# A change to a kernel

A Trainium2 kernel in raw Bass. Each change is traced through the code before it is run; then its result is given, and at the end why.

## The inputs

From the reference program:

~~~python
D_MODEL = 1024
BATCH = 1
SEQ = 512
DEPTH = 1
HEAD_DIM = 64
FOX_HEADS = 8
FOX_WIDTH = FOX_HEADS * HEAD_DIM
DIFF_HEADS = 4
DIFF_QK_DIM = 64
DIFF_V_DIM = 2 * DIFF_QK_DIM
DIFF_WIDTH = DIFF_HEADS * DIFF_V_DIM
MIX_WIDTH = FOX_WIDTH + DIFF_WIDTH
D_FF = ((8 * D_MODEL + 767) // 768) * 256
BLOCK_Q = 128
EPS = 1e-6
NEG_INF = -1e30
SPLIT_SIZES = (
    FOX_WIDTH,
    FOX_WIDTH,
    FOX_WIDTH,
    FOX_HEADS,
    2 * DIFF_HEADS * DIFF_QK_DIM,
    2 * DIFF_HEADS * DIFF_QK_DIM,
    DIFF_WIDTH,
)
IN_WIDTH = sum(SPLIT_SIZES)
GRID_W = 64
NA_HEADS = 8
NA_HEAD_DIM = 64
D_ATTN = NA_HEADS * NA_HEAD_DIM
NA_KH = 8
NA_KW = 16
Q_BLOCK_W = 16
K_BLOCK_W = 2 * NA_KW
N_COL_BLOCKS = GRID_W // Q_BLOCK_W
CONV_CH = 512
CONV_K = 31
D_FF_2 = 2816
FFN_CONV_K = 3
D_IN = 3 * D_ATTN + 2 * CONV_CH + 2 * D_MODEL
NEG = -1e30
_drawn_inputs = setup_inputs
def setup_inputs(seed=0):
    out = dict(first_inputs(seed))
    for name, value in second_inputs(seed + 1).items():
        if name != "x":
            out[name + "_2"] = value
    return out
def setup_inputs(seed=0):
    import zlib
    import numpy as np
    out = dict(_drawn_inputs(seed))
    spreads = {}
    factors = {'lambda_k1': 2.77,
     'lambda_q2': 2.911,
     'diff_norm_g': 4.305,
     'ffn_norm_g': 3.79,
     'b_in_2': 7.908,
     'rpb_2': 7.176,
     'conv_dw_b_2': 8.0,
     'conv_ln_g_2': 2.676,
     'conv_ln_b_2': 21.683,
     'ffn_dw_b_2': 7.623}
    for name, (base, spread) in spreads.items():
        noise = np.random.default_rng([zlib.crc32(name.encode()), seed]).standard_normal(out[name].shape)
        drawn = base * np.exp(spread * noise) if base else spread * noise
        out[name] = __import__('jax').numpy.asarray(drawn.astype(out[name].dtype))
    for name, factor in factors.items():
        out[name] = (out[name] * factor).astype(out[name].dtype)
    return out
~~~

## The kernel

This version passes the check below. Parts that the changes do not touch are left out, as marked.

~~~python
from contextlib import ExitStack
import numpy as np
import concourse.bass as bass
from concourse import mybir
F32 = mybir.dt.float32
F32R = mybir.dt.float32r
BF16 = mybir.dt.bfloat16
I32 = mybir.dt.int32
ALU = mybir.AluOpType
ACT = mybir.ActivationFunctionType
AX = mybir.AxisListType.X
P = 128
S = 512
D = 1024
KD = D // P
TC = S // P
FF = 2816
KF = FF // P
HD = 64
# ... lines 20 to 25 left out
ROWS = S // GRID
RH, CW = 8, 16
RPR, RPC = 2 * RH - 1, 2 * CW - 1
TAPS = 31
WIN = 48
def plan_units():
    u = []
    v = lambda m, c0: [(m, 4 * k, 4, c0 + 256 * h, 256) for h in range(2) for k in range(2)]
# ... lines 34 to 42 stand in the diff
    for j in range(1, 4):
        u += col("w_in", DQ + P * j) + col("w_in", DK + P * j)
# ... lines 45 to 47 left out
    marks = {"ffn1": len(u)}
# ... lines 49 to 53 left out
    NQ, NK, NV, CA, CB, GA, GB = 0, 512, 1024, 1536, 2048, 2560, 3584
# ... lines 55 to 63 stand in the diff
    for c in range(KD):
        u += col("w_in_2", GA + P * c)
# ... lines 66 to 82 left out
    at, loads, n = {}, [], 0
    for name, rows in VECS:
        at[name] = n
# ... lines 86 to 92 left out
def program(nc, d):
    units, marks = plan_units()
# ... lines 95 to 98 left out
    def at(name, off, shape, dt):
        return nc.alloc_sbuf_tensor_at(name, shape, dt, offset=base + off)
    XH = at("XH", 0, [P, KD, S], F32R)
    XL = at("XL", 16384, [P, KD, S], F32R)
# ... lines 103 to 109 left out
    R = at("R", 98432, [P, S], F32)
    RP = at("RP", 100480, [P, S], F32)
# ... lines 112 to 123 left out
    BIG = 125952
# ... lines 125 to 128 left out
        return dict(V=at("V" + tag, o, [P, TC, 8, 2, HD], F32R), VH=at("VH" + tag, o, [P, TC, S], F32R), VL=at("VL" + tag, o + 8192, [P, TC, S], F32R),
                    QA=at("QA" + tag, o + 16384, [P, 2, S], F32R), QB=at("QB" + tag, o + 20480, [P, 2, S], F32R),
                    KA=at("KA" + tag, o + 24576, [P, 2, S], F32R), KB=at("KB" + tag, o + 28672, [P, 2, S], F32R),
                    PTH=at("PTH" + tag, o + 32768, [P, TC, S], F32R), PTL=at("PTL" + tag, o + 40960, [P, TC, S], F32R))
    M1 = heads_memory("1", BIG + 32768)
# ... lines 134 to 146 left out
    Z = at("Z", 120576, [P, 4, TC * 8], F32)
    LAMV = at("LAMV", 121088, [P, 4, HD], F32)
# ... lines 149 to 155 stand in the diff
    BNR = at("BNR", BIG + 70144, [P, ROWS, 8, WIN], F32)
    UW = 544
    UO = 16
    U = at("U", BIG + 28672, [P, 4, UW], F32)
    M2 = heads_memory("2", BIG + 37376)
# ... lines 161 to 173 left out
    VEC = tiny("VEC", [P, n_vec], F32)
# ... lines 175 to 179 left out
    RT = tiny("RT", [P, TC], F32)
    LAM = tiny("LAM", [P, 8], F32)
    GG = tiny("GG", [P, 8], F32)
# ... lines 183 to 187 left out
    BT = tiny("BT", [P, 1], F32)
# ... lines 189 to 194 left out
    scratch = nc.dram_tensor("rpb_shifted", [N_SHIFT, 8 * RPR, WIN], F32, kind="Internal").ap()
    Y = [SQ[:, 0, :], SQ[:, 1, :], R[:, :], SS[:, 0, :]]
    RN2 = SS[:, 1, :]
    PS = ctx.enter_context(nc.psum_tensor("PS", [P, 8, S], F32))
    ACC, SCO, TRB, OB = 0, 2, 4, 6
    CZ = [[PS[:, SCO + 2 * j + v, :] for v in range(2)] for j in range(2)]
    Y_EARLY = [PS[:, TRB + c, :] for c in range(2)]
# ... lines 202 to 216 stand in the diff
        homes = [Y_EARLY[c] for t, c in early[:-2]] + [Y[c] for t, c in early[-2:] + during]
        homes += [Y_LATE[c] for t, c in late[:-2]] + [Y[c] for t, c in late[-2:]]
        return taps, homes, len(early), len(early) + len(during)
    def vcol(name, c, n=1):
        return VEC[:, vec_at[name] + c:vec_at[name] + c + n]
    sems = {}
    def sem(name):
        sems[name] = ctx.enter_context(nc.semaphore(name))
        return sems[name]
    x_in = [sem(f"x_in{t}") for t in range(TC)]
# ... lines 227 to 231 left out
    rpb_negated = sem("rpb_negated")
# ... lines 233 to 239 stand in the diff
    w_used = sem("w_used")
# ... lines 241 to 244 left out
    part_ready = sem("part_ready")
    acc_free = sem("acc_free")
    prod = sem("prod")
    act_done = sem("act_done")
    low_done = sem("low_done")
# ... lines 250 to 255 left out
    rstd_tokens = sem("rstd_tokens")
    rms_out = sem("rms_out")
    r_ready = sem("r_ready")
    rt_ps = sem("rt_ps")
    rt_ready = sem("rt_ready")
# ... lines 261 to 298 left out
    o_sum = sem("o_sum")
# ... lines 300 to 322 left out
    def grid3(ap, order):
        a, b = (GRID // 8, ROWS) if order == "perm" else (ROWS, GRID // 8)
# ... lines 325 to 349 stand in the diff
    for name in TL:
        H0[name], L0[name] = h, l
        h += per[name][0]
        l += per[name][1]
    def src_of(spec):
        m, k0, nk, c0, nc_ = spec
# ... lines 356 to 367 left out
    FAM = {"fox": dict(mem=M1, fill="foxf", v="v1", s0=0, t0=0, o0=0, o1=0, h0=0),
           "diff": dict(mem=M1, fill="difff", v="v2", s0=32, t0=32, o0=8, h0=8),
           "na": dict(mem=M2, fill="naf", v="v3", s0=64, t0=48, o0=12, o1=8, h0=16)}
    N_SCORES = 32
    LAST_STEP = N_SCORES + 4
    def fill_plan(kind):
        items = []
# ... lines 375 to 407 stand in the diff
        return range(n * i // k, n * (i + 1) // k)
# ... lines 409 to 420 left out
    def o_temp(kind):
        return OTN if kind == "na" else ODR[:, 0, :]
    def pair_index(kind, hd):
        return hd if kind == "diff" else hd // 2
    def half_rows(e):
        return slice(e * HD, e * HD + HD)
# ... lines 427 to 434 stand in the diff
        row, o = (64 + head // 2 if kind == "diff" else head), (1 - e) * HD
        return FAM[kind]["mem"]["KB"][o:o + 2, e, :].bitcast(F32), CR[row:row + 33:32, :].bitcast(F32)
    def heads_in(kind, head):
        return 16 * {"fox": 3 * (head // 2 + 1), "diff": 12 + 3 * (head // 2 + 1), "na": 24 + 2 * (head // 2 + 1)}[kind]
    HEAD_STEPS = {"fox": {5: [("fox", 2)], 8: [("fox", 3)], 13: [("fox", 4)], 16: [("fox", 5)], 21: [("fox", 6)],
                          24: [("fox", 7)], 30: [("diff", 0)], 32: [("diff", 1)]},
                  "diff": {5: [("diff", 2)], 8: [("diff", 3)], 12: [("diff", 4)], 16: [("diff", 5)], 20: [("diff", 6)],
# ... lines 442 to 456 stand in the diff
        sc, _, _ = family(kind)
        hd, half, qb = sc[i]
# ... lines 459 to 463 left out
    def slot_free(kind, i):
        t0 = FAM[kind]["t0"]
        if kind == "diff":
            hd, half, qb = family(kind)[0][i]
# ... lines 468 to 472 left out
    def _(sp):
        def load(n, s, src, width=UNIT, ncols=P):
# ... lines 475 to 518 left out
        sp.dma_start(by_query, shifted).then_inc(rpb_out, 16)
        for head in range(2):
            head_rows("fox", head)
        load_units(6, marks["ffn1"])
        def looped(lo, count, mats):
            with sp.Fori(0, count) as i:
                for s, (m, off, step) in enumerate(mats):
# ... lines 526 to 532 stand in the diff
                off = gq * 8 * 8 * RPR * WIN + (RH - 1 - qr) * 8 * WIN
                src = bass.AP(tensor=scratch.tensor, offset=off,
                              ap=[[8 * RPR * WIN, 8], [1, ROWS * 8 * WIN]])
                q0 = gq * 64 + qr * 8
                sp.dma_start(BNR[q0:q0 + 8, :, :, :].rearrange("p r h c -> p (r h c)"), src).then_inc(bias_in, 16)
        sp.wait_ge(rpb_out, 16)
# ... lines 539 to 556 left out
        def step(ins, wait=True):
# ... lines 558 to 563 left out
        step(pool.affine_select(out=IDF[:, :], in_=IDF[:, :], compare_op=ALU.not_equal, fill=1.0, base=0,
                                pattern=[[-1, P]], channel_multiplier=1))
# ... lines 566 to 571 left out
        step(pool.affine_select(out=STG[:, :], in_=STG[:, :], compare_op=ALU.is_gt, fill=1.0, base=384,
                                pattern=[[-1, 896]], channel_multiplier=1))
        step(pool.memset(CAUSAL[:, :], 0.0))
        step(pool.affine_select(out=CAUSAL[:, :], in_=CAUSAL[:, :], compare_op=ALU.is_ge, fill=-NEG, base=S - P,
                                pattern=[[-1, S]], channel_multiplier=1))
# ... lines 577 to 605 left out
    def _(pe):
# ... lines 607 to 613 left out
        def fm_chunks(n, s, bank, k0, ks, bh, bl, start, stop, ncols=P, c0=0):
# ... lines 615 to 619 left out
        def fm_tile(n, s, a, bh=XH, bl=XL, bank=None):
            pe.wait_ge(w_lo, 4 * n + s + 1)
            need_acc(a)
            bank = s % 2 if bank is None else bank
            fm_chunks(n, s, bank, 0, range(KD), bh, bl, True, True).then_inc(w_used, 1)
# ... lines 625 to 634 left out
        def v_tile(name, i):
            half, t, a = i // TC, i % TC, TL[name] + i
            v_chunks(UN[name] + 2 * half, t, a, range(KD))
# ... lines 638 to 651 left out
        def norm_sum(ss, which=0):
# ... lines 653 to 714 left out
        v_tile("v1", 0)
        pe.wait_ge(fl_row, 1)
# ... lines 717 to 723 stand in the diff
            for i, part in enumerate((LFH, LFL)):
# ... lines 725 to 732 stand in the diff
            mem, s0, t0, o0 = f["mem"], f["s0"], f["t0"], f["o0"]
            def scores(i):
                hd, half, qb = sc[i]
# ... lines 736 to 765 left out
            def pv_half(hd, half):
                g = o0 + hd
# ... lines 768 to 773 stand in the diff
                                                    for qb in (2 * half, 2 * half + 1))]
# ... lines 775 to 778 left out
                ins.then_inc(pv_ready if half else pv_first, 1)
            def pv(hd):
                g = o0 + hd
# ... lines 782 to 788 stand in the diff
                for n, kc in enumerate(range(4)):
# ... lines 790 to 810 left out
            for i in range(LAST_STEP + 1):
# ... lines 812 to 814 left out
                    outputs(i)
# ... lines 816 to 825 stand in the diff
                    if i == it["s0"]:
# ... lines 827 to 838 left out
                    if i == it["s1"]:
                        ins.then_inc(w_used if it["ends"] else part_ready, 1)
                if i < n:
                    outputs(i)
# ... lines 843 to 849 stand in the diff
            pe.wait_ge(o_free, 8 + k + 1)
        def half_units(name, bh, bl, k0=0, hook=None, chunk_ready=None):
# ... lines 852 to 903 left out
            fm_tile(u // 4, u % 4, TL["cab"] + (i - 2 if i < 4 else i), bank=early_bank(i) if i < 4 else None)
        for i in range(2):
            u = UN["na0"] + i
# ... lines 907 to 913 stand in the diff
            for s in range(4):
                fm_tile(i + UN["gates_a"] // 4, s, 4 * i + s + TL["gates_a"])
# ... lines 916 to 929 left out
            fm_tile(u // 4, u % 4, TL["out2"] + (c if c > 3 else c - 2), MH2, ML2)
# ... lines 931 to 974 left out
    def _(act):
# ... lines 976 to 981 left out
        def hi_next(u):
            if u + 4 < NU:
                hi_part(u // 4 + 1, u % 4, units[u + 4][2] * units[u + 4][4])
# ... lines 985 to 989 left out
        def tile_t(a, n=S):
            return T[:, a % 4, 4:4 + n]
# ... lines 992 to 999 left out
        for c in range(KD):
            act.wait_ge(part_ready, c + 1)
            act.activation(XH[:, c, :], PS[:, init_bank(c), :], ACT.Copy, scale=vcol("mix_norm_g", c)).then_inc(act_done, 1)
# ... lines 1003 to 1006 left out
        act.activation(WFH[:, :, :], WFR[:, :, :], ACT.Copy).then_inc(wf_split, 1)
        act.wait_ge(sq_tokens, TC)
# ... lines 1009 to 1025 stand in the diff
            aq, ak = head_tiles(kind, head)
            act.wait_ge(acc_free, ak + 1)
            if kind != "na" and f["h0"] + head >= 2 or kind == "na" and head >= 2:
                act.wait_ge(sc_ready, f["s0"] + 4 * (head - 1))
                act.wait_ge(head_in[e], heads_in(kind, head) - 16 * (2 if kind == "na" else 3))
            for name, a, bias in (("QA", aq, B8[r, head // 2:head // 2 + 1]), ("KA", ak, vcol("b_in_2", 4 + head // 2)[r, :])):
                if kind == "na":
                    ins = act.activation(f["mem"][name][r, e, :], tile_t(a)[r, :], ACT.Identity, bias=bias)
                else:
                    ins = act.activation(f["mem"][name][r, e, :], tile_t(a)[r, :], ACT.Copy)
# ... lines 1036 to 1039 left out
        def gate_logs(i):
            if i == 1:
                act.wait_ge(fl_step, 2)
                act.activation(LAM[:, 2:4], LAM[:, 0:2], ACT.Exp).then_inc(fl_act, 1)
                act.wait_ge(fl_step, 8)
# ... lines 1045 to 1061 stand in the diff
            act.activation(SG[:, gate_place(c), :], tile_t(a), ACT.Identity,
                           bias=vcol("b_in_2", 28 + c)).then_inc(act_done, 1)
        def diff_hi(hd):
            act.wait_ge(od_scaled, hd + 1)
            act.activation(MH[:, 4 + hd, :], ODN[:, hd, :], ACT.Copy, scale=GD[:, 0:1]).then_inc(oh_done, 1)
# ... lines 1067 to 1071 left out
            act.activation(M1["VH"][:, i, 0:256], tile_t(a, 256), ACT.Copy).then_inc(act_done, 1)
            if i < 2:
                hi_next(UN["v2"] + i)
        def attention(kind):
            f = FAM[kind]
            sc, tr, ready_after = family(kind)
            mem, s0, t0, o0 = f["mem"], f["s0"], f["t0"], f["o0"]
            n = len(sc)
# ... lines 1080 to 1095 stand in the diff
                    act.wait_ge(pv_ready, o0 + hd + 1)
                    act.activation(o_temp(kind)[own, :], PS[other, OB + (o0 + hd) % 2, :], ACT.Copy).then_inc(o_half, 1)
# ... lines 1098 to 1155 left out
                if kind == "diff" and i == LAST_STEP:
                    act.wait_ge(od_ps, 4)
                    act.activation(OF[3], PS[:, OB + (o0 + 3) % 2, :], ACT.Ln, bias=BT[:, 0:1],
                                   scale=1.0 / P).then_inc(od_r, 1)
                    act.wait_ge(od_r, 7)
                    act.activation(OF[3], OF[3], ACT.Exp, scale=-0.5).then_inc(od_r, 1)
# ... lines 1162 to 1171 stand in the diff
        attention("diff")
# ... lines 1173 to 1180 left out
        residual_tiles("out1", "ffn_norm_g", 0, lambda c: [UN["out1"] + c // 2] if c % 2 else [])
# ... lines 1182 to 1223 left out
        act.activation(RN2, RN2, ACT.Exp, scale=-0.5).then_inc(r_ready, 1)
        act.activation(R[:, :], R[:, :], ACT.Exp, scale=-0.5).then_inc(r_ready, 1)
        for i in range(8):
# ... lines 1227 to 1229 left out
            act.activation(tile_t(a), tile_t(a), func,
                           bias=vcol("b_in_2", (12 if i % 2 == 0 else 16) + i // 2)).then_inc(act_done, 1)
            hi_next(UN["cab"] + i)
        for i in range(2):
            head_part("na", i)
            hi_next(UN["na0"] + i)
        def bias_columns(r):
# ... lines 1237 to 1243 stand in the diff
            act.wait_ge(act_done, H0["gates_b"] + c + 1)
            act.activation(SG[:, gate_place(c), :], SG[:, gate_place(c), :], ACT.Sigmoid).then_inc(gate_ready, 1)
        with act.Fori(0, 2) as i:
            for s in range(4):
                hi_part(i + UN["gates_a"] // 4 + 1, s)
                act.wait_ge(acc_free, 4 * i + s + TL["gates_a"] + 1)
                act.activation(SG[:, bass.ds(4 * i + s, 1), :], T[:, s, 4:4 + S], ACT.Sigmoid,
                               bias=VEC[:, bass.ds(4 * i + s + vec_at["b_in_2"] + 20, 1)]).then_inc(act_done, 1)
# ... lines 1252 to 1275 left out
            act.activation(MH2[:, c, :], tile_t(TL["conv_out"] + c), ACT.Copy).then_inc(act_done, 1)
        residual_tiles("out2", "norm2_g_2", 28, lambda c: [UN["out2"] + c])
# ... lines 1278 to 1326 left out
    def _(dve):
# ... lines 1328 to 1332 left out
        def tile_t(a, n=S):
            return T[:, a % 4, 4:4 + n]
        def ps(a, n=S):
            return PS[:, ACC + a % 2, 0:n]
# ... lines 1337 to 1359 left out
        def slots_drained(name):
            dve.wait_ge(act_done, H0[name])
            dve.wait_ge(low_done, L0[name])
# ... lines 1363 to 1380 left out
        def add_square(k, i, which=0, slot=0, total=None, squares=SQ):
# ... lines 1382 to 1397 left out
            tile_ready("init", c)
# ... lines 1399 to 1421 left out
        dve.reciprocal(RT[:, :], RT[:, :]).then_inc(rstd_tokens, 1)
# ... lines 1423 to 1425 left out
        dve.tensor_tensor(WFL[:, :, :], WFR[:, :, :], WFH[:, :, :].bitcast(F32), ALU.subtract).then_inc(wf_split, 1)
        def rt_copy(k):
# ... lines 1428 to 1461 stand in the diff
            qk_scale(TL[name] + i, i, r)
# ... lines 1463 to 1533 left out
        dve.tensor_tensor(FLR[0:8, :], PS[0:8, TRB, :], R[0:8, :], ALU.mult).then_inc(fl_row, 1)
        dve.wait_ge(vec_t, 2)
        dve.tensor_copy(VEC[:, 8:], PS[:, OB, 8:n_vec]).then_inc(vec_ready, 1)
        dve.wait_ge(vec_ready, 2)
# ... lines 1538 to 1544 stand in the diff
        dve.wait_ge(rpb_out, 16)
        def fill_take(it, kind, r):
            what, i, a = it["what"], it["idx"], it["a"]
            if what == "qk":
                if it["ends"]:
                    dve.wait_ge(w_used, it["unit"] + 1)
                heads_drained(a)
# ... lines 1552 to 1558 stand in the diff
            elif what == "gb":
                gate_take(i)
            else:
                if it["ends"]:
                    dve.wait_ge(w_used, it["unit"] + 1)
# ... lines 1564 to 1591 left out
        def attention(kind, r, behind=None, before_fills=None):
            f = FAM[kind]
# ... lines 1594 to 1601 stand in the diff
                    g = s0 + i
# ... lines 1603 to 1605 left out
                    src = PS[:, SCO + g % 2, 0:w]
# ... lines 1607 to 1610 left out
                    first = 2 * 8 * ROWS if qb == 0 else 0
# ... lines 1612 to 1659 left out
                if kind != "diff" and i - 5 in ready_after and ready_after[i - 5] % 4 == 3:
                    hd = ready_after[i - 5] // 4
# ... lines 1662 to 1668 stand in the diff
                        dve.tensor_tensor(ML[rr, hd // 2, :], bank[rr, :], MH[rr, hd // 2, :].bitcast(F32),
                                          ALU.subtract).then_inc(o_free, 1)
                    else:
                        dve.tensor_tensor(grid3(NAL[rr, hd // 2, :], "natural"), natural_of(bank[rr, :]),
                                          grid3(NAH[rr, hd // 2, :].bitcast(F32), "natural"),
                                          ALU.subtract).then_inc(o_free, 1)
# ... lines 1675 to 1687 stand in the diff
            step(dve.tensor_copy(QC[:, :], QI[:, 1:2]))
# ... lines 1689 to 1691 left out
        mask_steps = [
# ... lines 1693 to 1697 left out
            lambda: step(dve.tensor_scalar(MKS[:, 2, :], MKS[:, 0, :], float(CW - 1), None, ALU.is_le)),
# ... lines 1699 to 1705 stand in the diff
        def residual(name, gain, sq0):
            for c in range(KD + 1):
                if c < KD:
                    tile_ready(name, c)
                    dve.tensor_tensor(X[:, c, :], PS[:, out_tile_bank(name, c), :], X[:, c, :], ALU.add).then_inc(acc_free, 1)
# ... lines 1711 to 1744 left out
                tile_ready("down1", c)
                dve.tensor_tensor(X[:, c, :], ps(TL["down1"] + c), X[:, c, :], ALU.add).then_inc(acc_free, 1)
# ... lines 1747 to 1749 left out
                dve.tensor_tensor(XL[:, k, :], tile_t(TL["down1"] + k), XH[:, k, :].bitcast(F32),
                                  ALU.subtract).then_inc(low_done, 1)
# ... lines 1752 to 1759 left out
        taps, homes, n_early, n_during = tap_plan()
        n_taps = [0]
        def conv_taps(n, limit=len(taps)):
            for k in range(n_taps[0], min(n_taps[0] + n, limit)):
                n_taps[0] += 1
                t, c = taps[k]
                src = U[:, c, UO - TAPS // 2 + t:UO - TAPS // 2 + t + S]
                w = vcol("conv_dw_w_2", 4 * t + c)
                if t == 0:
                    dve.wait_ge(low_done, L0["cab"] + c + 1)
# ... lines 1770 to 1776 stand in the diff
                    dve.wait_ge(conv_done, before + 1)
                    dve.scalar_tensor_tensor(out=homes[k], in0=src, scalar=w, in1=homes[before], op0=ALU.mult,
                                             op1=ALU.add).then_inc(conv_done, 1)
        slots_drained("cab")
# ... lines 1781 to 1785 left out
                tile_ready("cab", i)
# ... lines 1787 to 1801 left out
        slots_drained("na0")
        for i in range(2):
            qk_take("na0", i, RP[:, :])
            if i == 0:
                conv_taps(5, n_early)
# ... lines 1807 to 1819 stand in the diff
            dve.wait_ge(act_done, H0["gates_a"] + i - 3)
# ... lines 1821 to 1831 left out
            tile_ready("na_out", c)
            if c == 0:
                dve.wait_ge(act_done, H0["na_out"])
            dve.tensor_tensor(SG[:, c, :], PS[:, out_tile_bank("na_out", c), :], SG[:, c, :], ALU.mult).then_inc(acc_free, 1)
# ... lines 1836 to 1860 left out
                tile_ready("conv_out", c)
# ... lines 1862 to 1865 left out
                dve.tensor_tensor(tile_t(a), PS[:, out_tile_bank("conv_out", c), :], SG[:, gate_place(c), :],
                                  ALU.mult).then_inc(acc_free, 1)
# ... lines 1868 to 1963 left out
~~~

## The check

Each version is built for the chip and then run in the instruction-level simulator with its race detector on. The run must end, and the outputs must be finite and agree with the reference within bounds. A version can fail by a data race, a semaphore race, a deadlock, NaN or inf, wrong values, a read of memory that it has not written, or a refusal by the build. The simulator fills memory that was never written with NaN and refuses most reads of bytes that still belong to an earlier tile. The race detector takes semaphore waits and drains, with what follows from them, as order. Queue order serves between TensorE's matmuls and transposes, except in the row-tile case below; on another engine it does not order a compute instruction's write after an earlier compute instruction's read, whatever the distance. It also counts as data races, when nothing orders them, two engines on one PSUM bank and 32-partition quadrant, reads included; two matmuls from different row tiles of one tiling mode into one bank and quadrant; and two Pool instructions in which different Q7 cores both read or both write the same 16 partitions, the cores being counted from each operand's start partition. A wait on an engine's compute instruction covers its earlier compute instructions. Most reads of SBUF or PSUM bytes last written under another tensor's name are refused, padding included.

## Change 1, to the kernel above

~~~diff
--- before.py
+++ after.py
@@ -34,9 +34,12 @@
     col = lambda m, c0: [(m, 0, 8, c0, 128)]
     FOX_Q, FOX_K, FOX_V, DQ, DK, DV = 0, 512, 1024, 1544, 2056, 2568
     u += col("w_in", FOX_Q) + col("w_in", FOX_K)
-    u += v("w_in", FOX_V)
+    u += v("w_in", FOX_V)[:2]
     for j in range(1, 4):
-        u += col("w_in", FOX_Q + P * j) + col("w_in", FOX_K + P * j)
+        u += col("w_in", FOX_Q + P * j)
+        if j == 3:
+            u += v("w_in", FOX_V)[2:]
+        u += col("w_in", FOX_K + P * j)
     u += col("w_in", DQ) + col("w_in", DK)
     u += v("w_in", DV)[:2]
     out_a = [("w_out", 0, 4, 256 * c, 256) for c in range(4)]
@@ -55,9 +58,12 @@
     for j in range(4):
         u += col("w_in_2", CA + P * j) + col("w_in_2", CB + P * j)
     for j in range(4):
-        u += col("w_in_2", NQ + P * j) + col("w_in_2", NK + P * j)
+        u += col("w_in_2", NQ + P * j)
+        if j == 3:
+            u += v("w_in_2", NV)[2:]
+        u += col("w_in_2", NK + P * j)
         if j == 0:
-            u += v("w_in_2", NV)
+            u += v("w_in_2", NV)[:2]
     marks["gates"] = len(u)
     for c in range(KD):
         u += col("w_in_2", GB + P * c)
@@ -149,7 +155,6 @@
     MKS = at("MKS", 100480, [P, 3, S], F32)
     FLR = at("FLR", 122112, [P, S], F32)
     KC = at("KC", 106624, [P, S], F32)
-    BVB = at("BVB", BIG + 82432, [P, S], F32)
     NAH = at("NAH", BIG, [P, 4, S], F32R)
     NAL = at("NAL", BIG + 8192, [P, 4, S], F32R)
     BN = at("BN", BIG + 16384, [P, 8, WIN * ROWS], F32)
@@ -202,15 +207,14 @@
     Y_LATE = [PS[:, OB + c % 2, :] if c < 2 else PS[:, SCO + c - 2, :] for c in range(4)]
     def tap_plan():
         early = [(t, 0) for t in range(6)]
-        for t in range(21):
+        for t in range(17):
             early += [(t, 1), (t + 6, 0)]
         during = []
-        for t in range(4):
-            during += [(t + 21, 1), (t, 2), (t + 27, 0), (t, 3)]
-        for t in range(4, 10):
-            during += [(t + 21, 1), (t, 2), (t, 3)]
-        for t in range(10, 12):
-            during += [(t, 2), (t, 3)]
+        for t in range(8):
+            during += [(t + 17, 1), (t, 2), (t + 23, 0), (t, 3)]
+        for t in range(8, 12):
+            during += [(t + 17, 1), (t, 2), (t, 3)]
+        during += [(29, 1), (30, 1)]
         late = [(t, c) for t in range(12, TAPS) for c in (2, 3)]
         taps = early + during + late
         assert sorted(taps) == [(t, c) for t in range(TAPS) for c in range(4)]
@@ -233,7 +237,6 @@
     rpb_out = sem("rpb_out")
     bias_in = sem("bias_in")
     bias_ready = sem("bias_ready")
-    bv_in = sem("bv_in")
     w_landed = [sem(f"w_landed{i}") for i in range(2)]
     w_hi = sem("w_hi")
     w_lo = sem("w_lo")
@@ -325,25 +328,25 @@
         return ap.rearrange("p (a b c) -> p a b c", a=a, b=b)
     TL = {}
     n_tile = 0
-    for name, n in [("init", 8), ("fox0", 2), ("v1", 8), ("foxf", 8), ("v2", 4), ("difff", 18), ("out1", 8),
-                    ("ffn1", 44), ("down1", 8), ("cab", 8), ("na0", 2), ("v3", 8), ("naf", 6), ("gates_b", 8),
+    for name, n in [("init", 8), ("fox0", 2), ("v1", 4), ("foxf", 12), ("v2", 4), ("difff", 18), ("out1", 8),
+                    ("ffn1", 44), ("down1", 8), ("cab", 8), ("na0", 2), ("v3", 4), ("naf", 10), ("gates_b", 8),
                     ("gates_a", 8),
                     ("na_out", 8), ("conv_out", 8), ("out2", 8), ("ffn2", 44), ("down2", 8)]:
         TL[name] = n_tile
         n_tile += n
-    UN = {"fox0": 0, "v1": 2, "foxf": 6, "v2": 14, "difff": 16, "out1": 28, "ffn1": marks["ffn1"],
+    UN = {"fox0": 0, "v1": 2, "foxf": 4, "v2": 14, "difff": 16, "out1": 28, "ffn1": marks["ffn1"],
           "down1": marks["down1"], "cab": marks["down1"] + 24, "na0": marks["down1"] + 32,
-          "v3": marks["down1"] + 34, "naf": marks["down1"] + 38, "gates_b": marks["gates"], "gates_a": marks["gates"] + 8,
+          "v3": marks["down1"] + 34, "naf": marks["down1"] + 36, "gates_b": marks["gates"], "gates_a": marks["gates"] + 8,
           "na_out": marks["na_out"], "conv_out": marks["na_out"] + 4, "out2": marks["na_out"] + 8,
           "ffn2": marks["ffn2"], "down2": marks["down2"]}
-    assert UN["out1"] + 4 == UN["ffn1"] and UN["naf"] + 6 == UN["gates_b"]
+    assert UN["out1"] + 4 == UN["ffn1"] and UN["naf"] + 8 == UN["gates_b"]
     PT0, n_part = {}, 0
     for name in TL:
         PT0[name] = n_part
-        n_part += {"init": 8, "v": 6, "v2": 3, "difff": 7, "out1": 4, "na_out": 4, "conv_out": 4}.get("v" if name in ("v1", "v3") else name, 0)
-    per = {"init": (8, 8), "v1": (8, 8), "fox0": (0, 0), "foxf": (0, 0), "v2": (4, 4), "difff": (4, 0),
-           "out1": (8, 8), "ffn1": (44, 22), "down1": (8, 8), "cab": (8, 4), "v3": (8, 8), "na0": (0, 0),
-           "naf": (0, 0), "gates_b": (8, 0), "gates_a": (8, 0), "na_out": (0, 0), "conv_out": (8, 8), "out2": (8, 8),
+        n_part += {"init": 8, "v1": 3, "foxf": 3, "v2": 3, "difff": 7, "out1": 4, "v3": 3, "naf": 3, "na_out": 4, "conv_out": 4}.get(name, 0)
+    per = {"init": (8, 8), "v1": (4, 0), "fox0": (0, 0), "foxf": (4, 0), "v2": (4, 4), "difff": (4, 0),
+           "out1": (8, 8), "ffn1": (44, 22), "down1": (8, 8), "cab": (8, 4), "v3": (4, 0), "na0": (0, 0),
+           "naf": (4, 0), "gates_b": (8, 0), "gates_a": (8, 0), "na_out": (0, 0), "conv_out": (8, 8), "out2": (8, 8),
            "ffn2": (0, 22), "down2": (0, 9)}
     H0, L0 = {}, {}
     h = l = 0
@@ -375,33 +378,48 @@
         def add(what, idx, a, unit, s0, s1, ends=True, part=0):
             items.append(dict(what=what, idx=idx, a=a, unit=unit, s0=s0, s1=s1, ends=ends, part=part))
         a, u = TL[FAM[kind]["fill"]], UN[FAM[kind]["fill"]]
-        qk_steps = [(0, 2), (3, 5)] + [(4 * f - 2, 4 * f + 1) for f in range(2, 8)]
         if kind == "fox":
-            for f in range(8):
-                add("qk", f, a + f, u + f, *qk_steps[f])
-            for i in range(3):
-                add("v", i, TL["v2"] + i, UN["v2"], N_SCORES + i, N_SCORES + i, False, PT0["v2"] + i + 1)
+            order = [("qk", 1, 0, 2), ("qk", 2, 3, 5), ("qk", 3, 6, 8), ("qk", 4, 9, 11), ("v", 0, 12, 13), ("v", 1, 14, 14),
+                     ("v", 2, 15, 16), ("v", 3, 17, 17), ("qk", 5, 18, 21), ("qk", 6, 22, 25), ("qk", 7, 26, 29)]
+            a, u = a + 1, u + 1
         elif kind == "na":
-            for f in range(6):
-                add("qk", f, a + f, u + f, *qk_steps[f])
-            for c in range(KD):
-                s0 = N_SCORES - 10 + 2 * c
-                add("gb", c, TL["gates_b"] + c, UN["gates_b"] + c, s0, min(s0 + 1, LAST_STEP))
+            order = [("qk", 0, 0, 2), ("qk", 1, 3, 5), ("qk", 2, 6, 8), ("qk", 3, 9, 11), ("qk", 4, 12, 13), ("v", 0, 14, 14),
+                     ("v", 1, 15, 15), ("v", 2, 16, 16), ("v", 3, 17, 17), ("qk", 5, 18, 20)]
         else:
             order = [("qk", 0, 0, 2), ("qk", 1, 3, 5), ("qk", 2, 6, 8), ("qk", 3, 9, 11), ("qk", 4, 12, 14), ("qk", 5, 15, 17),
                      ("v", 0, 18, 19), ("v", 1, 20, 21), ("v", 2, 22, 22), ("v", 3, 23, 23),
                      ("oa", 0, 24, 25), ("oa", 1, 26, 27), ("oa", 2, 28, 29), ("oa", 3, 30, 30), ("oa", 4, 31, 32),
                      ("oa", 5, 33, 34), ("oa", 6, 35, 35), ("oa", 7, LAST_STEP, LAST_STEP)]
-            for what, idx, s0, s1 in order:
-                ends = what == "qk" or what == "oa" and idx % 2 == 1 or what == "v" and idx == 3
-                add(what, idx, a, u, s0, s1, ends, PT0["difff"] + (idx + 1 if what == "v" else 3 + idx // 2 + 1))
-                a += 1
-                u += ends * (2 if what == "v" else 1)
+        for what, idx, s0, s1 in order:
+            ends = what == "qk" or what == "oa" and idx % 2 == 1 or what == "v" and idx == 3
+            add(what, idx, a, u, s0, s1, ends, PT0[FAM[kind]["fill"]] + (idx + 1 if what == "v" else 3 + idx // 2 + 1))
+            a += 1
+            u += ends * (2 if what == "v" else 1)
+        if kind == "fox":
+            for i in range(TC):
+                add("v2", i, TL["v2"] + i, UN["v2"], N_SCORES - 2 + 2 * i, min(N_SCORES - 1 + 2 * i, LAST_STEP), i == 3,
+                    PT0["v2"] + i + 1)
+        elif kind == "na":
+            for c in range(KD):
+                s0 = N_SCORES - 11 + 2 * c
+                add("gb", c, TL["gates_b"] + c, UN["gates_b"] + c, s0, s0 + 1)
         return items
     def fills_done(kind, step):
         return [it for it in fill_plan(kind) if it["s1"] == step]
     def values_due(kind, step):
-        return [it for it in fill_plan(kind) if kind == "diff" and it["what"] == "v" and it["s1"] == step - 1]
+        return [it for it in fill_plan(kind) if it["what"] == "v" and it["s1"] == step - 1]
+    def values_place(kind, t, half):
+        mem = FAM[kind]["mem"]
+        if kind == "diff":
+            c = slice(256 * half, 256 * half + 256)
+            return mem["VH"][:, t, c], mem["VL"][:, t, c]
+        return tuple(mem["V"][:, t, 4 * half:4 * half + 4, j, :] for j in range(2))
+    def values_shape(kind, ap):
+        return ap if kind == "diff" else ap.rearrange("p (h c) -> p h c", c=HD)
+    def first_values(name, i):
+        return dict(what="first", idx=i, a=TL[name] + i, unit=UN[name], part=PT0[name] + i + 1)
+    def late_values(kind):
+        return max(it["a"] for it in fill_plan(kind) if it["what"] == "v") + 1
     def fill_chunks(it, step, n):
         k = it["s1"] - it["s0"] + 1
         i = step - it["s0"]
@@ -427,8 +445,10 @@
     def head_tiles(kind, head):
         pair = head // 2
         if pair == 0:
-            a = {"fox": TL["fox0"], "diff": TL["foxf"] + 6, "na": TL["na0"]}[kind]
+            a = {"fox": TL["fox0"], "diff": TL["foxf"] + 10, "na": TL["na0"]}[kind]
             return a, a + 1
+        if kind == "fox" and pair == 1:
+            return TL["foxf"], TL["foxf"] + 1
         return tuple(it["a"] for it in fill_plan(kind) if it["what"] == "qk" and it["idx"] in (2 * pair - 2, 2 * pair - 1))
     def bias_rows_of(kind, head):
         e = head % 2
@@ -442,15 +462,15 @@
                            24: [("diff", 7)]},
                   "na": {5: [("na", 2)], 8: [("na", 3)], 13: [("na", 4)], 16: [("na", 5)], 21: [("na", 6)],
                          24: [("na", 7)]}}
-    EVEN_DONE = 28
+    EVEN_DONE, ODD_DONE = 28, 31
     HEADS_BEFORE = {}
-    for kind, first in (("fox", UN["foxf"] + 6), ("diff", UN["difff"] + 6), ("na", UN["naf"] + 6)):
+    for kind, first in (("fox", UN["foxf"] + 7), ("diff", UN["difff"] + 6), ("na", UN["naf"] + 7)):
         for i, head in enumerate(range(2, 8)):
             later = 1 if kind == "diff" else 0
             HEADS_BEFORE.setdefault(first + i + later, []).append((kind, head))
     for head in range(2):
         HEADS_BEFORE.setdefault(UN["difff"] + 2 + head, []).append(("diff", head))
-        HEADS_BEFORE.setdefault(UN["naf"], []).append(("na", head))
+        HEADS_BEFORE.setdefault(UN["na0"] + 6, []).append(("na", head))
     PRF = PR[:, :, :].rearrange("p a b -> p (a b)")
     P0_AT = (0, P, 3 * P, 6 * P)
     def p_place(kind, i, w):
@@ -526,7 +546,6 @@
                     src = d[m].rearrange("(k p) n -> p k n", p=P)[:, 0:KD, bass.ds(i * step + off, P)]
                     load(i + lo // 4, s, src)
         looped(marks["ffn1"], KF // 2, [("w_gate", 0, 256), ("w_up", 0, 256), ("w_gate", P, 256), ("w_up", P, 256)])
-        sp.dma_start(BVB[:, :], d["b_in_2"][1024:1536].partition_broadcast(P)).then_inc(bv_in, 16)
         load_units(marks["down1"], marks["down1"] + 28)
         def bias_rows(qr):
             for gq in range(2):
@@ -717,7 +736,7 @@
         for t in range(TC):
             ins = pe.transpose(PS[:, TRB + 1, 8 * t:8 * t + 8], FLR[0:8, t * P:(t + 1) * P], IDF[0:8, 0:8])
         ins.then_inc(fl_ps, 1)
-        for i in range(1, 4):
+        for i in range(1, TC):
             v_tile("v1", i)
         pe.wait_ge(lf_ready, 2)
         for t in range(TC):
@@ -725,8 +744,7 @@
                 ins = pe.matmul(PS[:, TRB + 1, :], part[:, t, :], TRI[:, 384 - P * t:896 - P * t],
                                 start=(t == 0 and i == 0), stop=(t == TC - 1 and i == 1))
         ins.then_inc(cum_ps, 1)
-        for i in range(4, 8):
-            v_tile("v1", i)
+        fm_tile(UN["foxf"] // 4, UN["foxf"] % 4, TL["foxf"])
         def attention(kind):
             f = FAM[kind]
             sc, tr, ready_after = family(kind)
@@ -768,6 +786,8 @@
                 pe.wait_ge(ptl_done, t0 + 4 * hd + 2 * half + 2)
                 if half == 0 and g >= 2:
                     pe.wait_ge(o_free, g - 1)
+                if half == 0 and hd == 4:
+                    pe.wait_ge(acc_free, late_values(kind))
                 values = mem["V"][:, :, hd, :, :].rearrange("p t a b -> p t (a b)")
                 q = slice(256 * half, 256 * half + 256)
                 kcs = [kc for kc in range(4) if any(keys_of(kind, qb)[0] <= kc < keys_of(kind, qb)[1]
@@ -782,7 +802,7 @@
                 pe.wait_ge(ptl_done, t0 + 4 * hd + 4)
                 if hd >= 2:
                     pe.wait_ge(od_sum, hd - 1)
-                    pe.wait_ge(acc_free, TL["difff"] + 10)
+                    pe.wait_ge(acc_free, late_values(kind))
                 else:
                     pe.wait_ge(o_free, g - 1)
                 vc = slice(hd * P, hd * P + P)
@@ -816,10 +836,7 @@
                 for it in fill_plan(kind):
                     if not it["s0"] <= i <= it["s1"]:
                         continue
-                    if it["what"] == "v" and kind == "fox":
-                        v_tile("v2", it["idx"])
-                        continue
-                    if it["what"] == "v":
+                    if it["what"][0] == "v":
                         v_chunks(it["unit"], it["idx"], it["a"], fill_chunks(it, i, KD))
                         continue
                     u, bank = it["unit"], it["a"] % 2
@@ -843,7 +860,6 @@
                 if i - 2 in ready_after:
                     transposes(ready_after[i - 2])
         attention("fox")
-        v_tile("v2", 3)
         attention("diff")
         def mixed_ready(k):
             pe.wait_ge(oh_done, 8 + k + 1)
@@ -907,7 +923,7 @@
             fm_tile(u // 4, u % 4, TL["na0"] + i)
         pe.wait_ge(r_mix, 1)
         rt_transposes(RP)
-        for i in range(8):
+        for i in range(TC):
             v_tile("v3", i)
         attention("na")
         with pe.Fori(0, 2) as i:
@@ -1009,17 +1025,17 @@
         act.wait_ge(dve_made, 1)
         act.activation(RT[:, :], RT[:, :], ACT.Sqrt, bias=BT[:, 0:1], scale=1.0 / D).then_inc(rms_tokens, 1)
         hi_part(0, 3)
-        def v_parts(name, mem, hook):
-            for i in range(8):
-                a = TL[name] + i
-                act.wait_ge(acc_free, a + 1)
-                hook(i)
-                h0 = 4 * (i // 4)
-                act.activation(mem["V"][:, i % 4, h0:h0 + 4, 0, :], tile_t(a, 256).rearrange("p (h c) -> p h c", c=HD),
-                               ACT.Copy).then_inc(act_done, 1)
-                if i % 4 == 3:
-                    hi_next(UN[name] + 2 * (i // 4))
-                    hi_next(UN[name] + 2 * (i // 4) + 1)
+        def v_hi(kind, it):
+            t, half = it["idx"], int(it["what"] == "v")
+            if t < 3:
+                act.wait_ge(part_ready, it["part"])
+            else:
+                act.wait_ge(w_used, it["unit"] + 2)
+            act.activation(values_place(kind, t, half)[0], values_shape(kind, PS[:, ACC + it["a"] % 2, 0:256]), ACT.Copy,
+                           scale=RT[:, t:t + 1]).then_inc(act_done, 1)
+            if t == 3:
+                hi_next(it["unit"])
+                hi_next(it["unit"] + 1)
         def head_part(kind, head):
             f, e = FAM[kind], head % 2
             r = half_rows(e)
@@ -1045,17 +1061,21 @@
                 act.activation(Z[:, 2, :], Z[:, 1, :], ACT.Exp, scale=-1.0).then_inc(fl_act, 1)
                 act.wait_ge(fl_act, 2)
                 act.activation(Z[:, 2, :], Z[:, 2, :], ACT.Ln, bias=1.0).then_inc(fl_act, 1)
-            if i == 4:
+            if i == TC:
                 act.wait_ge(cum_ps, 1)
                 act.wait_ge(cr_dve, 1)
                 act.activation(CR[0:8, :], PS[0:8, TRB + 1, :], ACT.Copy).then_inc(cr_act, 1)
                 act.activation(CT[32:40, :], PS[32:40, TRB + 1, :], ACT.Copy).then_inc(cr_act, 1)
-            if i == 5:
                 act.wait_ge(cr_dve, 2)
                 for head in range(2):
                     dst, src = bias_rows_of("fox", head)
                     act.dma_start(dst, src).then_inc(head_in[head], 16)
-        v_parts("v1", M1, gate_logs)
+        for i in range(TC):
+            gate_logs(i)
+            v_hi("fox", first_values("v1", i))
+        gate_logs(TC)
+        act.activation(LAM[:, 6:7], BT[:, :], ACT.Exp)
+        hi_next(UN["foxf"])
         def gate_part(c):
             a = TL["gates_b"] + c
             act.wait_ge(acc_free, a + 1)
@@ -1080,16 +1100,7 @@
             norm_q = []
             for i in range(LAST_STEP + 1):
                 for it in values_due(kind, i):
-                    t = it["idx"]
-                    if t < 3:
-                        act.wait_ge(part_ready, it["part"])
-                    else:
-                        act.wait_ge(w_used, it["unit"] + 2)
-                    act.activation(mem["VH"][:, t, 256:512], PS[:, ACC + it["a"] % 2, 0:256], ACT.Copy,
-                                   scale=RT[:, t:t + 1]).then_inc(act_done, 1)
-                    if it["ends"]:
-                        hi_next(it["unit"])
-                        hi_next(it["unit"] + 1)
+                    v_hi(kind, it)
                 if kind != "diff" and i - 5 in ready_after and ready_after[i - 5] % 4 == 3:
                     hd = ready_after[i - 5] // 4
                     own, other = half_rows(hd % 2), half_rows(1 - hd % 2)
@@ -1162,10 +1173,10 @@
                 for kind_, head in HEAD_STEPS[kind].get(i, []):
                     head_part(kind_, head)
                 for it in fill_plan(kind):
-                    if it["what"] == "gb" and max(it["s1"], EVEN_DONE) == i:
+                    if it["what"] == "gb" and max(it["s1"], EVEN_DONE if it["idx"] < 4 else ODD_DONE) == i:
                         gate_part(it["idx"])
                 for it in fills_done(kind, i):
-                    if it["ends"] and it["what"] != "v" and i < LAST_STEP:
+                    if it["ends"] and it["what"][0] != "v" and i < LAST_STEP:
                         hi_next(it["unit"])
         attention("fox")
         act.wait_ge(vec_ready, 2)
@@ -1237,7 +1248,11 @@
             act.wait_ge(bias_in, 16 * 16)
             act.activation(BN[:, :, :].rearrange("p h (g r c) -> p h g r c", r=ROWS, c=8)[:, :, :, r, :],
                            BNR[:, r, :, :].rearrange("p h (g c) -> p h g c", c=8), ACT.Copy).then_inc(bias_ready, 1)
-        v_parts("v3", M2, bias_columns)
+        for i in range(TC):
+            bias_columns(2 * i)
+            bias_columns(2 * i + 1)
+            v_hi("na", first_values("v3", i))
+        act.activation(LAM[:, 6:7], BT[:, :], ACT.Exp)
         attention("na")
         hi_next(UN["gates_b"] + KD - 1)
         for c in range(KD):
@@ -1428,34 +1443,27 @@
             dve.wait_ge(rt_ps, k)
             dve.tensor_copy(RT[:, :], PS[:, SCO + 1, :].rearrange("p (t q) -> p t q", q=P)[:, :, 0]).then_inc(rt_ready, 1)
             dve.wait_ge(rt_ready, k)
-        def v_take(name, i, bias=False):
-            a, c0, t = TL[name] + i, 256 * (i // 4), i % 4
+        def v_take(name, i):
+            a, t = TL[name] + i, i
             tile_ready(name, i)
             heads_drained(a)
-            if i >= 4:
-                dve.wait_ge(low_done, L0[name] + i - 3)
-            if bias:
-                dve.scalar_tensor_tensor(out=tile_t(a, 256), in0=ps(a, 256), scalar=RT[:, t:t + 1],
-                                         in1=BVB[:, c0:c0 + 256], op0=ALU.mult, op1=ALU.add).then_inc(acc_free, 1)
-            else:
-                dve.tensor_scalar(tile_t(a, 256), ps(a, 256), RT[:, t:t + 1], None, ALU.mult).then_inc(acc_free, 1)
+            dve.tensor_scalar(tile_t(a, 256), ps(a, 256), RT[:, t:t + 1], None, ALU.mult).then_inc(acc_free, 1)
         def v_low(name, i, mem):
             a, c0, t = TL[name] + i, 256 * (i // 4), i % 4
             dve.wait_ge(act_done, H0[name] + i + 1)
-            if name == "v2":
-                hi, lo, src = mem["VH"][:, t, c0:c0 + 256], mem["VL"][:, t, c0:c0 + 256], tile_t(a, 256)
-            else:
-                hi, lo = (mem["V"][:, t, c0 // HD:c0 // HD + 4, j, :] for j in range(2))
-                src = tile_t(a, 256).rearrange("p (h c) -> p h c", c=HD)
-            dve.tensor_tensor(lo, src, hi.bitcast(F32), ALU.subtract).then_inc(low_done, 1)
-        def v_phase(name, mem, bias, extra):
-            slots_drained(name)
-            for i in range(8 + 1):
-                if i < 8:
-                    v_take(name, i, bias)
-                if i >= 1:
-                    v_low(name, i - 1, mem)
+            dve.tensor_tensor(mem["VL"][:, t, c0:c0 + 256], tile_t(a, 256), mem["VH"][:, t, c0:c0 + 256].bitcast(F32),
+                              ALU.subtract).then_inc(low_done, 1)
+        def v_lo(kind, it, name):
+            t, half = it["idx"], int(it["what"] == "v")
+            hi, lo = values_place(kind, t, half)
+            dve.wait_ge(act_done, H0[name] + t + 1)
+            dve.scalar_tensor_tensor(out=lo, in0=values_shape(kind, ps(it["a"], 256)), scalar=RT[:, t:t + 1],
+                                     in1=hi.bitcast(F32), op0=ALU.mult, op1=ALU.subtract).then_inc(acc_free, 1)
+        def v_phase(kind, name, extra):
+            for i in range(TC):
+                v_lo(kind, first_values(name, i), name)
                 extra(i)
+            extra(TC)
         def qk_take(name, i, r):
             tile_ready(name, i)
             heads_drained(TL[name] + i)
@@ -1538,7 +1546,9 @@
         step(dve.tensor_tensor(GG[:, :], vcol("final_norm_g", 0, 8), vcol("norm1_g_2", 0, 8), ALU.mult))
         step(dve.tensor_scalar(B8[:, :], vcol("b_in_2", 0, 4), -HD ** -0.5, None, ALU.mult))
         step(dve.tensor_scalar(GD[:, :], vcol("diff_norm_g", 0), 1.0 - LAM_INIT, None, ALU.mult))
-        v_phase("v1", M1, False, log_forget)
+        v_phase("fox", "v1", log_forget)
+        slots_drained("foxf")
+        qk_take("foxf", 0, R[:, :])
         for part in ("PTH", "PTL"):
             step(dve.memset(M1[part][:, 3, 2 * P:3 * P].bitcast(F32), 0.0))
             step(dve.memset(M1[part][:, 1, 0:P].bitcast(F32), 0.0))
@@ -1552,7 +1562,7 @@
                 if kind == "diff" and i < TC:
                     dve.wait_ge(low_done, L0["v2"] + i + 1)
                 qk_scale(a, i, r)
-            elif what == "v":
+            elif what == "v2":
                 if i == 0:
                     slots_drained("v2")
                 v_take("v2", i)
@@ -1594,8 +1604,8 @@
             sc, tr, ready_after = family(kind)
             mem, s0, t0, o0, name = f["mem"], f["s0"], f["t0"], f["o0"], f["fill"]
             n = len(sc)
-            if kind != "diff":
-                slots_drained(name)
+            if kind == "na":
+                slots_drained("na0")
             for i in range(LAST_STEP + 1):
                 if i < n:
                     hd, half, qb = sc[i]
@@ -1662,7 +1672,11 @@
                     bank = PS[:, OB + (o0 + hd) % 2, :]
                     own = half_rows(hd % 2)
                     dve.wait_ge(o_half, f["o1"] + hd + 1)
-                    dve.tensor_tensor(bank[own, :], bank[own, :], o_temp(kind)[own, :], ALU.add).then_inc(o_sum, 1)
+                    if kind == "fox":
+                        dve.tensor_tensor(bank[own, :], bank[own, :], o_temp(kind)[own, :], ALU.add).then_inc(o_sum, 1)
+                    else:
+                        dve.scalar_tensor_tensor(out=bank[own, :], in0=bank[own, :], scalar=vcol("b_in_2", 8 + hd // 2)[own, :],
+                                                 in1=o_temp(kind)[own, :], op0=ALU.add, op1=ALU.add).then_inc(o_sum, 1)
                     dve.wait_ge(oh_done, o0 + hd + 1)
                     rr = slice((hd % 2) * HD, (hd % 2) * HD + HD)
                     if kind == "fox":
@@ -1675,13 +1689,9 @@
                 if before_fills:
                     before_fills(i)
                 for it in values_due(kind, i):
-                    t = it["idx"]
-                    dve.wait_ge(act_done, H0["difff"] + t + 1)
-                    dve.scalar_tensor_tensor(out=mem["VL"][:, t, 256:512], in0=ps(it["a"], 256), scalar=RT[:, t:t + 1],
-                                             in1=mem["VH"][:, t, 256:512].bitcast(F32), op0=ALU.mult,
-                                             op1=ALU.subtract).then_inc(acc_free, 1)
+                    v_lo(kind, it, f["fill"])
                 for it in fills_done(kind, i):
-                    if kind == "fox" or it["what"] != "v":
+                    if it["what"] != "v":
                         fill_take(it, kind, r)
         def query_column():
             step(dve.tensor_scalar(QI[:, 1:2], QI[:, 0:1], GRID - 1, None, ALU.bitwise_and))
@@ -1699,7 +1709,6 @@
             lambda: step(dve.tensor_tensor(MKS[:, 1, :], MKS[:, 1, :], MKS[:, 2, :], ALU.mult)),
             lambda: step(dve.tensor_scalar(NMB[:, 1, :], MKS[:, 1, :], NEG, -NEG, ALU.mult, ALU.add))]
         attention("fox", R[:, :], lambda i: mask_steps[i]() if i < len(mask_steps) else None)
-        v_take("v2", 3)
         attention("diff", R[:, :], lambda i: v_low("v2", i - 1, M1) if 1 <= i <= TC else None, diff_heads)
         diff_normed(3)
         diff_low(3)
@@ -1770,7 +1779,7 @@
                     if c == 2:
                         dve.wait_ge(x1_done, KD)
                     if c == 3:
-                        dve.wait_ge(acc_free, TL["v3"] + 8)
+                        dve.wait_ge(acc_free, TL["v3"] + 4)
                     dve.tensor_scalar(homes[k], src, w, vcol("conv_dw_b_2", c), ALU.mult, ALU.add).then_inc(conv_done, 1)
                 else:
                     before = taps.index((t - 1, c))
@@ -1807,13 +1816,12 @@
         for i in range(2):
             head_low("na", i)
         rt_copy(1)
-        dve.wait_ge(bv_in, 16)
-        v_phase("v3", M2, True, lambda i: conv_taps(2, n_early))
+        v_phase("na", "v3", lambda i: conv_taps(2, n_early))
         dve.wait_ge(bias_ready, ROWS)
         for part in ("PTH", "PTL"):
             step(dve.memset(M2[part][:, 1, 3 * P:S].bitcast(F32), 0.0))
             step(dve.memset(M2[part][:, 2, 0:P].bitcast(F32), 0.0))
-        attention("na", RP[:, :], lambda i: conv_taps(2 if N_SCORES - 8 <= i < N_SCORES else int(i % 4 != 3), n_during))
+        attention("na", RP[:, :], lambda i: conv_taps(2 if N_SCORES - 8 <= i <= N_SCORES else 1, n_during))
         for i in range(8):
             a = TL["gates_a"] + i
             tile_ready("gates_a", i)
~~~

### Trace

**Step 1. The hunks in order.**
- Units: V half 1 moves between Q3 and K3, for "fox" and "na".
- BVB, `bv_in` and its DMA go.
- Taps are redistributed over early and during.
- Tables TL, UN, PT0 and `per` change: v1 and v3 shrink to 4 tiles, foxf grows to 12, naf to 10.
- `fill_plan` gains V fills. `values_place`, `v_hi` and `v_lo` are new: ScalarE now reads ACC banks and RT directly.
- `head_tiles` and HEADS_BEFORE (keys `+7`) change.
- PE: `v_tile` runs TC times, an early foxf tile is added, and the PV waits use `late_values`.
- DVE: `v_phase` is reduced, and the "na" bias is added at the output.

**Step 2. Do the units match the fills?** `w_in` units: Q0 0, K0 1, V 2-3, Q1 4, K1 5, Q2 6, K2 7, Q3 8, V 9-10, K3 11, DQ 12, DK 13, DV 14-15. The fox fills start at unit 5: qk1-4 take 5-8, v takes 9 (then `u += 2`), qk5-7 take 11-13. The tiles are foxf+1..4, +5..8, +9..11. `TL["foxf"] + 10` is therefore DQ, as `head_tiles` says. For "na", with offsets from `marks["down1"]`: na0 32-33, V 34-35, naf 36-40, V 41-42, K3 43, gates_b 44, as the new assert demands. These agree.

**Step 3. Is the value bias right in its new place?** `b_in_2` columns 0-3 serve Q, 4-7 K and 12 on the convolution, so 8-11 are V. `vcol("b_in_2", 8 + hd // 2)[own, :]` takes the 64 rows of that head. A bias on V adds unchanged after PV only if the rows of P sum to one; that normalization is in omitted lines. The instruction has one PSUM input (`bank`), an SBUF input and a [64,1] SBUF scalar, so it is legal on VectorE.

**Step 4. Are the ACC banks safe?** `v_hi` waits `part_ready` (or `w_used`), reads `PS[:, ACC + a % 2, 0:256]`, and increments `act_done`. `v_lo` waits `act_done >= H0[name] + t + 1`, reads the same bank, and increments `acc_free`. ScalarE and VectorE thus never share the bank at once. In "fox" the values fall due at steps 14, 15, 17 and 18, after qk4 (11) and before qk5 (21), so `acc_free` rises in tile order. The late halves are read from head 4 on, after `pe.wait_ge(acc_free, late_values(kind))`. That closes the V half.

**Step 5. Who orders the RT read on ScalarE?** `v_hi` uses `scale=RT[:, t:t + 1]`.

For "fox", DVE runs `dve.reciprocal(RT...)`, then the fox0 takes that raise `acc_free`. If the fox heads 0 and 1 precede v1 on ScalarE, `head_part` waits that `acc_free` and the read is covered.

For "na", the DVE order is: `qk_take("na0", i, RP)` for both i, `head_low("na", i)`, then `rt_copy(1)`, which writes RT by `dve.tensor_copy(RT[:, :], PS[:, SCO + 1, :]...).then_inc(rt_ready, 1)`, and only then `v_phase("na", "v3", ...)`.

The ScalarE order is: `head_part("na", 0)` and `(1)`, whose wait `acc_free, ak + 1` reaches the na0 takes and so only instructions before `rt_copy(1)`; `hi_next`; `bias_columns(0)` and `(1)`, which wait `bias_in`, an SP load; then `v_hi("na", first_values("v3", 0))`, which waits `part_ready, it["part"]`.

**Step 6. Does `part_ready` carry the order?** PE runs `rt_transposes(RP)`, then `v_tile("v3", 0)`. With two ACC banks, tile a needs the take of tile a-2. Tile v3+0 needs na0 tile 0, and tile v3+1 needs na0 tile 1. Both takes precede `rt_copy(1)` on DVE. So `part_ready` for t = 0 and t = 1 can be reached with `rt_copy(1)` still unexecuted. PE's own `rt_transposes` only feeds `rt_copy`; it does not wait for it.

For t = 2, PE needs the `acc_free` of `v_lo` t = 0, which follows `rt_copy(1)` on DVE, so t = 2 and t = 3 are ordered. For t = 0 and t = 1 no printed line on ScalarE or PE waits `rt_ready`. The old code took v3 on DVE (`v_take` with `RT`), behind `dve.wait_ge(rt_ready, k)` on the same engine, and ScalarE read only the scaled tile after `acc_free`. That protection went away with the move. DVE writes RT while ScalarE reads RT[:, 0:1] and RT[:, 1:2], and no semaphore lies between. The overview page of the Trainium skill says that engines run in parallel and synchronize only through semaphores. This is a data race, unless the omitted part of `v_chunks` or `head_part` holds an `rt_ready` wait.

**Step 7. Do the head loads on SP still interleave with `hi_next`?** HEADS_BEFORE for "na" now starts at `UN["naf"] + 7`, offset 43: head 2 at 43, 3 at 44, 4 at 45, 5 at 46, 6 at 47, 7 at 48. `hi_next(u)` splits unit u+4, so unit 47 is split by the end of unit 43. That is ("qk", 5, 18, 20), at ScalarE step 20. Head 6 is prepared by ScalarE at step 21 (`21: [("na", 6)]`). If SP's `head_rows` waits for that head before it loads unit 47, ScalarE at step 20 waits for a load that stands behind its own step 21. In "fox" the same place is unit 15: split at step 21, head 6 also at step 21, and `head_part` comes before the fills, so that one passes. The "na" plan is a cycle. The waits of `head_rows` are in omitted lines, but its copies can hardly precede the head's data.

**Step 8. T slots and taps.** T slots are a % 4. foxf+9 (slot of foxf+1) and foxf+10 (slot of foxf+2) follow the waits on `act_done` in `v_lo`, which come after heads 2-5 on ScalarE. Those are covered. Tap counts: channel 0 has 6 + 17 early and 8 during, 31 in all; channel 1 has 17 + 12 + 2 = 31; channels 2 and 3 have 12 during and 19 late.

**Step 9. Weighing.** Two faults stand. The RT race lies in the v3 phase, ahead of the "na" attention, and no order exists on any schedule as far as the printed lines show. The head-6 cycle comes at step 20 of that attention, later in the run, and rests on an omitted wait. The detector should meet ScalarE's read of RT against `rt_copy(1)` first. The forecast is a data race, with a hang as the next likeliest result.

Verdict before the run: it fails with a data race (chance of passing: 6 in 100).

### Result

The version failed with a data race.

~~~text
RaceCondition: Single-core race (core 0)
WRITE(RT_127) without proper synchronization with prior op READ(RT_127) which is Activation instruction #485, but this WRITE is only synchronized with Activation instructions through #481.
Prior Instruction I-7532 : ACT Activation wait:S[part_ready]>=29 out=[dt.float32r@V2_99_set:[[4096, 128], [128, 4], [1, 64]]] in=[dt.float32@PS_set:[[4096, 128], [1, 256]], 0, dt.float32@RT_127_set:[[4, 128], [1, 1]], 0] func=ActivationFunctionType.Copy  update:S[act_done]++1
Current Instruction I-9826 : DVE TensorCopy wait:S[rt_ps]>=1 out=[dt.float32@RT_127_set:[[4, 128], [1, 4]]] in=[dt.float32@PS_set+1536:[[4096, 128], [128, 4]]]  update:S[rt_ready]++1
~~~

## Trying a fix

Steps 5 and 6 found it: Activation #485 waits part_ready>=29 (v3 tile 0) and reads RT_127; I-9826, rt_copy(1), is synchronized only through #481. ScalarE must wait rt_ready before the v3 reads. The na cycle of step 7 likely holds too, for heads 6 and 7; mended alongside.

~~~diff
--- before.py
+++ after.py
@@ -465,5 +465,5 @@
     EVEN_DONE, ODD_DONE = 28, 31
     HEADS_BEFORE = {}
-    for kind, first in (("fox", UN["foxf"] + 7), ("diff", UN["difff"] + 6), ("na", UN["naf"] + 7)):
+    for kind, first in (("fox", UN["foxf"] + 7), ("diff", UN["difff"] + 6), ("na", UN["naf"] + 8)):
         for i, head in enumerate(range(2, 8)):
             later = 1 if kind == "diff" else 0
@@ -1249,4 +1249,5 @@
             act.activation(BN[:, :, :].rearrange("p h (g r c) -> p h g r c", r=ROWS, c=8)[:, :, :, r, :],
                            BNR[:, r, :, :].rearrange("p h (g c) -> p h g c", c=8), ACT.Copy).then_inc(bias_ready, 1)
+        act.wait_ge(rt_ready, 1)
         for i in range(TC):
             bias_columns(2 * i)
~~~

The wait puts all v3 reads of RT after rt_copy(1), which needs only work that ScalarE has already issued, so no cycle arises. With +8, head 6 goes before unit 48 (split at step 22) and head 7 before unit 49 (split at step 24, after its head_part), the places of the passing version. Omitted lines could still hide a wait too many, or a fault in the late fills or gate slots. Passing is more likely than not. Chance of passing: 72 in 100.

The patched version passed the check.

The pass confirms that `act.wait_ge(rt_ready, 1)` cures the RT race. The wait stands ahead of `bias_columns(0)` and `bias_columns(1)`, which do not read RT, so it orders them after `rt_copy(1)` too; the fault asks for it only before the first v3 `v_hi`. The `+8` hunk was not tested alone and rests on left-out waits of `head_rows`; it also moves "na" heads 2 to 5 one unit later, which heads 6 and 7 do not call for. The "fox" reads of RT still lean on left-out lines, and the patched version was not run on a chip.

## Why change 1 failed

The deciding rule is from the overview page of the Trainium skill: engines run in parallel and synchronize only through semaphores. Before the change DVE scaled the v3 rows in `v_take`, behind its own `dve.wait_ge(rt_ready, k)`, and ScalarE read only the scaled T tile after `acc_free`. On a chip the order is missing too: a high part scaled by RT's earlier contents would leave its difference to `v_lo`.

The trace in hindsight. The forecast of a data race was right, and step 6 decided it. Its claim for t = 0 is the pair that the message names; its claim for t = 1 is likely, but no run shows it.

Recounted and holding: the units and tiles of step 2, the due steps 14, 15, 17 and 18 of step 4, and the 31 taps per channel of step 8.

The "fox" half of step 5 rests on an "If". The runs reported nothing there, yet no printed wait stands between `dve.reciprocal(RT[:, :], RT[:, :])` and the first "fox" values on ScalarE. A wait on `rstd_tokens`, which that instruction raises, would state the order. Step 6 leans on the unseen `need_acc`, step 3 on unseen normalization, and step 7 on the unseen waits of `head_rows`.

The cycle of step 7 is likely real, but the failing version stopped before that point and the patched version no longer has it. The step missed that head 7 has the same shape: `hi_next(44)` at step 22 needs unit 48, while head 7 comes at step 24. In the patched version head 6 stands before unit 48 and head 7 before unit 49, which is split at step 24 after `head_part`.

To carry over. When a change moves an operation to another engine, list every operand it reads, small per-partition scalars included, and find the semaphore by which the new engine waits for the last writer of each; a wait on a third engine counts only if what it waits for is itself ordered after that write, directly or through further waits. Where the operand is written again later, that writer must in turn be ordered after the moved reads.
